# A change to a kernel

A Trainium2 kernel in raw Bass. Each change is traced through the code before it is run; then its result is given, and at the end why.

## The inputs

From the reference program:

~~~python
D_MODEL = 1024
BATCH = 1
SEQ = 1024
DEPTH = 1
N_MEM = 256
A_HEADS = 4
A_HEAD_DIM = 64
A_V_DIM = 2 * A_HEAD_DIM
B_GROUPS = ((128, 1), (512, 4), (2048, 16))
B_HEADS_PER_GROUP = 4
B_HEAD_DIM = 128
C_HEADS = 4
C_HEAD_DIM = 128
N_BRANCHES = 3
BRANCH_WIDTH = 512
D_FF = -(-8 * D_MODEL // (3 * 256)) * 256
Q_BLOCK = 128
EPS = 1e-6
ALIBI_MAX_BIAS = 8.0
A_QK_COLS = A_HEADS * 2 * A_HEAD_DIM
A_V_COLS = A_HEADS * A_V_DIM
B_COLS = len(B_GROUPS) * B_HEADS_PER_GROUP * B_HEAD_DIM
C_Q_COLS = C_HEADS * C_HEAD_DIM
IN_SIZES = (A_QK_COLS, A_QK_COLS, A_V_COLS, B_COLS, B_COLS, B_COLS, C_Q_COLS)
D_IN = sum(IN_SIZES)
DEPTH_2 = 2
MEM_LEN = 256
HEAD_DIM = 64
N_MIX_HEADS = D_MODEL // HEAD_DIM
N_MEM_HEADS = 4
N_TOK_HEADS = N_MIX_HEADS - N_MEM_HEADS
TOK_WIDTH = N_TOK_HEADS * HEAD_DIM
MEM_WIDTH = N_MEM_HEADS * HEAD_DIM
MIX_WIDTH = TOK_WIDTH + MEM_WIDTH
Q_LORA = 384
KV_LORA = 256
QK_NOPE = 64
QK_ROPE = 32
V_DIM = HEAD_DIM
QK_DIM = QK_NOPE + QK_ROPE
CONV_W = 4
def setup_inputs(seed=0):
    out = dict(first_inputs(seed))
    for name, value in second_inputs(seed + 1).items():
        if name != "x":
            out[name + "_2"] = value
    return out
def setup_inputs(seed=0):
    import zlib
    import numpy as np
    out = dict(_drawn_inputs(seed))
    spreads = {}
    factors = {'norm_mix': 3.367,
     'b_gate': 8.0,
     'a_q_norm': 5.952,
     'a_k_norm': 6.366,
     'a_lambda_k1': 8.0,
     'a_lambda_q2': 8.0,
     'a_subln': 6.578,
     'b_q_norm': 8.0,
     'b_k_norm': 8.0,
     'mem_norm': 8.0,
     'c_q_norm': 8.0,
     'c_k_norm': 8.0,
     'norm_ffn': 3.95,
     'mem_2': 3.108,
     'mla_q_norm_2': 8.0,
     'mla_w_uq_2': 2.713,
     'mla_kv_norm_2': 8.0,
     'lru_conv_b_2': 6.271,
     'lru_b_rgate_2': 64.0,
     'lru_b_igate_2': 64.0,
     'w_mem_kv_2': 2.995,
     'ln_g_2': 3.972,
     'ln_b_2': 3.506}
    for name, (base, spread) in spreads.items():
        noise = np.random.default_rng([zlib.crc32(name.encode()), seed]).standard_normal(out[name].shape)
        drawn = base * np.exp(spread * noise) if base else spread * noise
        out[name] = __import__('jax').numpy.asarray(drawn.astype(out[name].dtype))
    for name, factor in factors.items():
        out[name] = (out[name] * factor).astype(out[name].dtype)
    return out
~~~

## The kernel

This version passes the check below. Parts that the changes do not touch are left out, as marked.

~~~python
import math
from contextlib import ExitStack
import numpy as np
import concourse.bass as bass
from concourse import mybir
from concourse.alu_op_type import AluOpType as ALU
F = mybir.dt.float32
R = mybir.dt.float32r
I32 = mybir.dt.int32
ACT = mybir.ActivationFunctionType
AX = mybir.AxisListType
T = 1024
EPS = 1e-6
LAMBDA_INIT = 0.8 - 0.6 * math.exp(-0.3 * 0)
ALPHA = 4.0 ** 0.25
NEG = -1e30
A_TAB = 385
B_TAB = (256, 384, 384)
A_SLOPES = [2.0 ** (-2.0 * (h + 1)) for h in range(4)]
A_FILL = ((0, 8, 11), (8, 8, 12), (16, 8, 12), (24, 8, 8))
GATE_ORDER = (0, 2, 1)
# ... lines 22 to 28 stand in the diff
def weight_plan():
    plan, extra = [], {}
    def add(*parts):
        plan.append(list(parts))
    for c in range(4):
        add(("w_mem_kv", 0, 8, [(256 * c, 256)]))
    for c in range(2):
        add(("w_in", 0, 8, [(6144 + 256 * c, 256)]))
    for part in ("qk0", "v0", "qk1", "qk2", "v2", "qk3"):
        h = int(part[-1])
        if part[0] == "v":
            add(("w_in", 0, 8, [(1024 + 128 * h, 256)]))
        else:
            add(("w_in", 0, 8, [(128 * h, 128), (512 + 128 * h, 128)]))
    def heads_b(g, j):
        o = (g * 4 + j) * 128
        add(("w_in", 0, 8, [(1536 + o, 128), (3072 + o, 128)]))
    heads_b(0, 0)
    for j in range(4):
        heads_b(1, j)
        if j == 0:
            add(("w_in", 0, 8, [(4608, 256)]))
        heads_b(2, j)
        add(("w_in", 0, 8, [(4608 + (4 + j) * 128, 128), (4608 + (8 + j) * 128, 128)]))
        if j < 3:
            heads_b(0, j + 1)
        if j == 1:
            add(("w_in", 0, 8, [(4608 + 256, 256)]))
    for g in GATE_ORDER:
        for d in range(8):
            add(("w_gate", 0, 8, [(g * 1024 + d * 128, 128)]), ("w_branch", g * 512, 4, [(d * 128, 128)]))
    for c in range(4):
        if c % 2:
            extra[len(plan)] = c // 2
        add(("w_out", c % 2 * 512, 4, [(c // 2 * 512, 512)]))
    f0 = 0
    for nf in FFN_PARTS:
        for f in range(f0, f0 + nf):
            add(("w_ffn_gate", 0, 8, [(f * 128, 128)]), ("w_ffn_up", 0, 8, [(f * 128, 128)]))
# ... lines 68 to 82 left out
    for c in range(4):
        if c >= 2:
            extra[len(plan)] = c - 2
        add(("w_out_2", c % 2 * 512, 4, [(c // 2 * 512, 512)]))
# ... lines 87 to 90 left out
    for c in range(4):
        if c >= 2:
            extra[len(plan)] = c - 2
        add(("w_out_2", 1024 + c % 2 * 512, 4, [(c // 2 * 512, 512)]))
# ... lines 95 to 98 left out
def col_layout():
    at = 0
    for name, n in (("a_q_norm", 1), ("a_k_norm", 1), ("a_subln", 1), ("b_q_norm", 1), ("b_k_norm", 1),
                    ("c_q_norm", 1), ("c_k_norm", 1), ("b_gate", 24), ("lam", 256), ("q_norm", 384),
                    ("kv_norm", 256), ("conv_w", 24), ("conv_b", 6), ("b_r", 6), ("b_i", 6), ("lru_lam", 6),
# ... lines 104 to 113 left out
        self.full, self.read, self.before = (filled, use), (drained, use), (drained, use - 1)
# ... lines 115 to 140 left out
        self.e, self.seen, self.step, self.steps, self.last = e, {}, step, 0, (step, 0)
    def wait_ge(self, sem, value):
        if self.seen.get(sem.name, 0) < value:
            self.seen[sem.name] = value
            self.e.wait_ge(sem, value)
# ... lines 146 to 148 left out
    def sig(self, signal):
        self.last = signal
        return signal[0]
    def inner(self):
        self.steps += 1
        self.last = (self.step, self.steps)
        return self.step
def build(nc, d):
# ... lines 157 to 162 left out
    with ctx:
# ... lines 164 to 168 left out
        def signal(name, by=1):
            counted[name] = counted.get(name, 0) + by
            return (semaphore(name), counted[name])
        work = []
        def emit(kind, r=None):
            work.append((kind, r))
        BASE = 16512
        KB = 1024
# ... lines 177 to 207 left out
        def col(name, i=0, n=None):
            o, m = COLS[name]
            return cols[:, o + i:o + i + (m if n is None else n)]
        def load(name, dst, src, *after):
            r = Rec()
            r.dst, r.src, r.after, r.landed = dst, src, flat(*after), signal("ld_" + name, 16)
            emit("load", r)
            return r.landed
# ... lines 216 to 242 left out
        def w_split():
# ... lines 244 to 250 left out
            by_pool = i >= POOL_FROM and plan[i][0][0] in POOL_SPLITS or \
                (*plan[i][0][:2], plan[i][0][3][0][0]) in POOL_ROWS
# ... lines 253 to 342 left out
        t_ident = load("ident", ident[:, :], d["ident"])
# ... lines 344 to 354 left out
        def row_T(src, t, ready, dst=None, unmix=False):
# ... lines 356 to 361 left out
            for q0 in range(0, nk, 4):
                nb = min(4, nk - q0)
                r = Rec()
                r.src, r.nb, r.ready, r.place = src[:, q0 * 128:(q0 + nb) * 128], nb, flat(ready), TB.take()
                r.hi, r.lo = hi_t[:, q0:q0 + nb, cut], lo_t[:, q0:q0 + nb, cut]
# ... lines 367 to 377 left out
        t_m = [load(f"mem{t}", min_[t][:, :], d["mem"][t * 128:(t + 1) * 128, :]) for t in range(2)]
        t_gbm = load("gbm", gbm[:, :], d["mem_norm_b"])
        w_load()
        t_cols = load("cols", cols[:, :], d["cols"])
        t_x = {t: load(f"x{t}", xin[t][:, :], mixed_rows(d["x"], t)) for t in range(2)}
        t_gb1 = load("gb1", gb1[:, :], d["norm_mix_b"])
        w_load()
        t_x.update({t: load(f"x{t}", xin[t][:, :], mixed_rows(d["x"], t)) for t in range(2, 8)})
# ... lines 386 to 497 left out
        def evac(place, dsts, *free):
            r = Rec()
            r.place, r.dsts, r.free = place, dsts, flat(*free)
            emit("evac", r)
            return place.read
        class Att:
# ... lines 504 to 508 left out
            def scores(self, *us):
# ... lines 510 to 515 left out
                jobs = [(u, comp) for u in us for comp in u.comps]
# ... lines 517 to 520 left out
            def scored(self, jobs):
                mxs = [u.kept[0] if u.kept else stat(len(comp.pieces)) for u, comp in jobs]
                at_ = [comp.col for _, comp in jobs]
                for p in range(len(jobs[0][1].pieces)):
                    g = Rec()
                    g.parts = []
                    for x, (u, comp) in enumerate(jobs):
                        q, rhs, bias = comp.pieces[p]
                        r = Rec()
                        r.u, r.place, r.bias = u, self.sb.take(), bias
                        r.blocks = list(zip(q, rhs)) if isinstance(q, list) else [(q, rhs)]
# ... lines 532 to 539 left out
                for x, (u, comp) in enumerate(jobs):
                    mx, r = mxs[x], g.parts[x]
                    np_ = mx.shape[-1]
                    x_ = Rec()
                    x_.u, x_.e, x_.scored, x_.mx = u, u.E[:, comp.col:at_[x]], r.place.read, mx
                    if u.kept:
                        x_.den = u.kept[1]
                    elif not self.paired:
                        x_.den = stat(1)
                    elif u.mate:
                        x_.den = u.mate.den2[:, 1:2]
                    else:
                        u.den2 = stat(2)
                        x_.den = u.den2[:, 0:1]
                    x_.nm = mx if np_ == 1 else stat(1)
                    if np_ > 1:
                        x_.scored = signal("row_max")
                    x_.many = np_ > 1
                    x_.done = signal("exp")
                    emit("exp", x_)
                    u.dens.append(x_.den)
                    u.exps.append(x_.done)
# ... lines 562 to 578 left out
            def probs(self, u):
# ... lines 580 to 583 left out
                for q0 in range(0, nb, step):
                    r = Rec()
                    r.u, r.q0, r.k, r.place, r.ready = u, q0, min(step, nb - q0), TB.take(), u.e_ready
# ... lines 587 to 606 left out
            def steps(self, units, lag_t, fill=None, fill_n=0, lag_v=1):
                n = len(units)
                for i in range(n + lag_t + lag_v + 1):
                    qk_early()
                    unit = lambda k: units[k] if 0 <= k < n else None
                    last = unit(i - lag_t - lag_v)
# ... lines 613 to 616 left out
                    scored = [unit(i)]
                    if self.together and self.paired:
                        scored = [unit(i), unit(i + 1)] if i % 2 == 0 else [None]
                    turns = [stage(*us) for stage, us in ((self.scores, scored), (self.probs, [unit(i - lag_t)]), (self.combine, [unit(i - 1)])) if us[0]]
# ... lines 621 to 630 left out
                    valued = unit(i - lag_t - lag_v)
# ... lines 632 to 636 left out
                    last = unit(i - lag_t - lag_v - 1)
# ... lines 638 to 642 left out
        def unit(comps, ready, scale, nblk, ew, V, post, finish, btok=None, vready=(), v_at=None):
            u = Rec()
            u.comps, u.ready, u.scale, u.nblk, u.ew, u.V = comps, ready, scale, nblk, ew, V
            u.post, u.finish, u.btok, u.vready, u.v_at = post, finish, flat(btok), list(vready), v_at
            u.ocol, u.mate, u.begin, u.after, u.later, u.oT_free, u.og = 0, None, None, None, None, [], None
            u.kept, u.scored, u.cuts = None, None, [(128 * k, 128) for k in range(nblk)]
            return u
        def comp(col_, pieces):
            c = Rec()
            c.col, c.pieces = col_, pieces
            return c
# ... lines 654 to 683 left out
        for c in range(2):
            ch = Chunk()
            def ev(t, p, c=c):
                qk_evac(t, p, 128, [(ckT[:, 2 * c + s, t * 128:(t + 1) * 128], col("c_k_norm"), None) for s in range(2)],
# ... lines 688 to 700 left out
        def projC(c):
            ch = Chunk()
            def ev(t, p):
                qk_evac(t, p, 128, [(cqT[:, 2 * c + s, t * 128:(t + 1) * 128], col("c_q_norm"), None) for s in range(2)],
# ... lines 705 to 712 left out
        t_tabA = load("tabA", atab[:, 0:4 * A_TAB], d["tabA"], mT[0].full, mT[1].full)
        t_outC = []
        units = []
        for h in range(4):
            for qt in range(8):
                u = unit([comp(0, [(cqT[:, h, qt * 128:(qt + 1) * 128], ckT[:, h, :], None)])],
                         lambda h=h: [fin_ck[3], fin_cq[7 if h < 2 else 15]], 128 ** -0.5, 2, 128,
                         [cV[:, k, h * 128:(h + 1) * 128] for k in range(2)], post_plain, fin_T, vready=[fin_cv[-1]])
                u.oT = coT[:, h, qt * 128:(qt + 1) * 128]
# ... lines 722 to 748 left out
        def projA(h):
            ch = Chunk()
            def ev(t, p):
                cut = slice(t * 128, (t + 1) * 128)
                qk_evac(t, p, 64, [(aq[h % 2][:, cut], aq_gain[:, h:h + 1], lambda: a_scored(h - 2)),
                                   (ak[h % 2][:, cut], col("a_k_norm"), None)],
# ... lines 755 to 774 left out
        def projB(g, j):
            ch = Chunk()
            def ev(t, p):
# ... lines 778 to 781 left out
                qk_evac(t, p, 128, [(dst[0], col("b_q_norm"), lambda: heads_free(g, j)), (dst[1], col("b_k_norm"), lambda: heads_free(g, j))],
# ... lines 783 to 848 left out
        def key_order(qt):
            r, i = qt // 2, qt % 2
            return [(r + m) % 4 for m in range(4)], [A_TAB * m + 129 - 128 * i - (r + m >= 4) for m in range(4)]
        for h in range(4):
            for qt in range(8):
                q, k, tb = aq[h % 2], ak[h % 2], atab
                res, at_ = key_order(qt)
                cut = slice(qt * 128, (qt + 1) * 128)
                comps = []
                for c in range(2):
                    half = slice(64 * c, 64 * c + 64)
                    pieces = []
                    for p in (0, 2):
                        step = at_[p + 1] - at_[p]
                        bias = tb[:, at_[p]:at_[p] + 2 * step].rearrange("p (g c) -> p g c", g=2)[:, :, 0:256]
                        pieces.append(([q[half, cut]] * 2, [k[half, 256 * x:256 * x + 256] for x in res[p:p + 2]], bias))
                    comps.append(comp(T * c, pieces))
                u = unit(comps, lambda h=h: [a_fin[h], t_tabA], A_SLOPES[h], 8, 128,
                         [aV[h % 3][:, 2 * x + y, :] for x in res for y in range(2)], post_norm, fin_T,
                         v_at=lambda h=h: a_vfin[h // 2])
                u.oT, u.og, u.oT_free = aoT[:, qt * 128:(qt + 1) * 128], subln8, oA_free[qt // 4]
                a_units.append(u)
                if qt % 4 == 3:
                    u.after = lambda fin, h=h, hf=qt // 4: store_half(h, hf, fin)
# ... lines 873 to 894 left out
        def gates():
            for g in GATE_ORDER:
                first = g == GATE_ORDER[0]
                def split_out():
                    for c in range(4):
                        r = Rec()
                        r.src, r.hi, r.lo = orw[:, c, :], ohi[:, c, :], olo[:, c, :]
                        r.free = flat(gm["load"][c // 2], b_read, gm["branch"])
# ... lines 903 to 905 left out
                    if g != GATE_ORDER[-1]:
                        nxt = GATE_ORDER[GATE_ORDER.index(g) + 1]
                        gm["load"] = [load(f"out{nxt}", orw[:, c:c + 2, :], d["outs"][nxt][:, c:c + 2, :],
# ... lines 909 to 957 left out
        def near_stats(j):
            near_kept[j] = store("stat", d["stat"][j].rearrange("a (t p) -> p a t", p=128), n_stat[:, :, :],
                                 b_units[16 * j + 7].exps, scattered=True)
            far_at[j] = load("stat", n_far[:, :, :].rearrange("p a (i r) -> p a i r", i=2),
                             d["stat"][j].rearrange("a (i p r) -> p a i r", i=2, r=4), near_kept[j], b_wts.get((j - 1, 1)))
        def b_weights(j, i):
# ... lines 964 to 972 left out
            w_at[j, i] = load("bw", bW[:, :].rearrange("p (a s) -> p a s", a=2), d["bw"][j, i:i + 1].broadcast_to((128, 2, 512)), w_kept[-1],
# ... lines 974 to 989 left out
        def near_unit(j, t):
# ... lines 991 to 993 left out
            V = [v0[0:64, 1024:1152] if t == 0 else v0[:, 128 * t - 64:128 * t + 64],
                 v0[0:64, 1152:1280] if t == 7 else v0[:, 128 * t + 64:128 * t + 192]]
            u = unit([comp(0, [(bq[0][:, 128 * t:128 * t + 128], bk[0][:, k0:k1], btab[j % 2][:, o:o + k1 - k0])])],
# ... lines 997 to 1004 left out
        def far_unit(j, i, r):
# ... lines 1006 to 1008 left out
            u = unit([comp(0, [([bq[1][:, qc], bq[2][:, qc]], [bk[1][:, kc], bk[2][:, kc]], far)])],
# ... lines 1010 to 1022 left out
        def load_table(j):
            t_tab = load(f"tabB{j % 2}", btab[j % 2][:, :], d["tabB"][j], b_units[16 * j - 17].exps if j > 1 else a_done)
# ... lines 1025 to 1035 left out
        def b_fills():
# ... lines 1037 to 1056 left out
            gm["load"] = [load("out0", orw[:, 0:2, :], d["outs"][0][:, 0:2, :], t_outA, b_units[55].s_full)]
            for n in range(12):
                if n == 8:
                    gm["load"].append(load("out0", orw[:, 2:4, :], d["outs"][0][:, 2:4, :], t_outA, b_units[63].s_full))
# ... lines 1061 to 1074 left out
        t_x1 = {t: load(f"xb{t}", x1[:, t, :], mixed_rows(d["x"], t), osp, gm["branch"]) for t in range(8)}
# ... lines 1076 to 1082 left out
        def row_tiles(chunks, lhs, blocks, add, finish, by_block=False, eager=True):
            w_eager[0] = eager
            def some(t, p, cs_, todo, n):
                nk = 8 // len(cs_)
                for x, ch in enumerate(cs_):
# ... lines 1088 to 1136 left out
        t_gbf = load("gbf", gbf[:, :], d["norm_ffn_b"], mix_read)
# ... lines 1138 to 1173 left out
        for nf in FFN_PARTS:
# ... lines 1175 to 1202 left out
            if f0 < 22:
# ... lines 1204 to 1213 left out
                if f0 == 18:
                    m2r = rest("m2r", [8, 256], F, 32 * KB)
                    t_m2 = load("mem2", m2r[:, :, :], d["mem2T"], m)
# ... lines 1217 to 1256 left out
        cs = rest("cs", [8, 16], F, 84 * KB)
        sn = rest("sn", [8, 16], F, 84 * KB + 512)
# ... lines 1259 to 1263 left out
        t_pos = load("pos", pos[:, :], d["pos"], scr_free)
# ... lines 1265 to 1268 left out
        def z_row(t):
            rr = []
            for o, n, name in ((0, 384, "q_norm"), (384, 256, "kv_norm")):
# ... lines 1272 to 1274 left out
                r.out, r.gain, r.free = r.src, col(name), []
# ... lines 1276 to 1304 left out
        emit("kr")
# ... lines 1306 to 1312 left out
        def gate_half(ch, s, w0, hf, parts, *free):
# ... lines 1314 to 1316 left out
            for a, b in zip(parts, parts[1:]):
# ... lines 1318 to 1341 left out
        def inh(name, shape, dtype, off):
            assert off + 4 * int(np.prod(shape)) <= 64 * KB
            return at(name, shape, dtype, H + off)
        mq = inh("mq", [8, 192], F, 0)
        mqT = [[inh(f"mqT{z_}{s}", [T], F, (6 + 8 * z_ + 4 * s) * KB) for s in range(2)] for z_ in range(2)]
        mkT = [[inh(f"mkT{z_}{s}", [T], F, (22 + 8 * z_ + 4 * s) * KB) for s in range(2)] for z_ in range(2)]
        mV = [inh(f"mV{i}", [8, 128], F, (38 + 4 * i) * KB) for i in range(2)] + [rest("mV2", [8, 128], F, 72 * KB)]
        mE = [inh(f"mE{i}", [T], F, (46 + 4 * i) * KB) for i in range(2)] + [rest("mE2", [T], F, 76 * KB)]
# ... lines 1350 to 1352 left out
        nE = [inh(f"nE{i}", [256], F, (46 + i) * KB) for i in range(4)]
        nPT = [inh(f"nPT{i}", [256], F, (54 + i) * KB) for i in range(4)]
        mPT = [inh(f"mPT{i}", [T], F, (54 + 4 * i) * KB) for i in range(2)] + [rest("mPT2", [T], F, 80 * KB)]
        mO = [inh(f"mO{i}", [128], F, 62 * KB + 512 * i) for i in range(2)]
        def post_pair(self, u):
            u.g_ready = flat(g_tok[u.strip])
            emit("pair_mul", u)
            u.fin = u.v_place.read
        def pair_units(qt, strip, make):
            us = []
            for s in range(2):
                u = make(s)
                u.strip = strip
                u.gate = gT[:, strip, qt * 128:(qt + 1) * 128]
                if s:
                    u.mate = us[0]
                us.append(u)
            return us
        def mem_units(kvl, *ready):
            us = []
            for p in range(2):
                for qt in range(8):
                    us += pair_units(qt, 6 + p, lambda s: unit(
                        [comp(0, [(qm[64 * s:64 * s + 64, p, qt * 128:(qt + 1) * 128], kvl[64 * s:64 * s + 64, 0, p, :], None)])],
                        lambda: list(ready), 64 ** -0.5, 2, 64,
                        [kvl[:, 1, k, (2 * p + s) * 64:(2 * p + s) * 64 + 64] for k in range(2)], post_pair, None,
                        vready=ready))
            return us
        mem_us = mem_units(kv[0], kv_tok[0], qm_tok)
        attG = Att([x[:, :] for x in gE], [x[:, :] for x in gPT], [x[:, :] for x in gO], SB2, OB2, together=True, paired=True)
        for s_ in (attG.E, attG.PT, attG.O):
            s_.free = [[z_last, kr_done] for _ in s_.bufs]
        attG.run(mem_us[:24], lag_t=2, lag_v=2, fill=first_gates(), fill_n=1)
        u = mem_us[23]
        for m in gate_strips(2, (0, 8), u.fin, u.v_full, u.exps[-1], u.s_full):
            pass
        h_free = [m]
        attN = Att([x[:, :] for x in nE], [x[:, :] for x in nPT], [x[:, :] for x in mO], SB2, OB2, together=True, paired=True)
        for s_ in (attN.E, attN.PT, attN.O):
            s_.free = [list(h_free) for _ in s_.bufs]
        pairs, n_done = [], []
        def kr_turns():
# ... lines 1395 to 1401 stand in the diff
            return flat(h_free, pairs[p - 2][-1].s_full if p >= 2 else None)
        def set_v(p):
# ... lines 1404 to 1411 stand in the diff
            qpair = (chi[:, 0:3, :], clo[:, 0:3, :])
            cpair = (chi[:, 3:5, :], clo[:, 3:5, :])
            for t0 in range(0, 8, 2):
                b = DB.take()
                for t in (t0, t0 + 1):
                    mm3(b, b.ps[:, (t - t0) * 192:(t - t0) * 192 + 192], views(qpair, sl(t * 128, 128)),
                        views(ch.part(0), slice(0, 192)), 3, ch.split, c_ready[0], last=t > t0)
# ... lines 1419 to 1427 stand in the diff
                evac(b, [(mkT[z_][s][0:64, cut], b.ps[64 * s:64 * s + 64, :]) for s in range(2)], set_q(p))
                yield
            for s in range(2):
                for t0 in (0, 4):
                    q = Rec()
                    q.place, q.rotated, q.free = DB.take(), r.done, set_q(p)
                    q.src = [mq[:, t0 + j, s * 96:s * 96 + 96] for j in range(4)]
                    q.dst = mqT[z_][s][0:96, t0 * 128:t0 * 128 + 512]
                    emit("mq_turn", q)
                    yield
            q_turned[0] = [q.place.full]
            p_fin[p] = q.place.read
            for t0 in range(0, 8 if p % 2 == 0 else 0, 2):
                b = DB.take()
                for t in (t0, t0 + 1):
                    m = mm3(b, b.ps[:, (t - t0) * 256:(t - t0 + 1) * 256], views(cpair, sl(t * 128, 128)),
                            views(ch.part(2), slice(0, 256)), 2, ch.split, last=t > t0)
                bv = b.ps[:, :].rearrange("p (t c) -> p t c", t=2)
                p_vfin[p] = p_vfin[p + 1] = evac(
                    b, [(mV[(p + x_) % 3][:, t0:t0 + 2, :], bv[:, :, 128 * x_:128 * x_ + 128]) for x_ in range(2)], set_v(p))
                yield
            ch.done(m)
        proj0, kr_places = proj(0), []
        def first_proj():
            for n in range(4):
                yield next(proj0)
            for place in kr_turns():
                kr_places.append(place)
# ... lines 1456 to 1466 stand in the diff
            s_.free = [[h_free, n_done] for _ in s_.bufs]
        for p in range(6):
            us = []
            for qt in (7, 6, 5, 4, 3, 2, 1, 0):
                def make(s, p=p, qt=qt):
                    z_ = p % 2
                    pieces = []
                    for k0 in range(0, qt + 1, 4):
                        n = min(4, qt + 1 - k0)
# ... lines 1476 to 1482 stand in the diff
            pairs.append(us)
        def fills_m():
            for p in range(1, 6):
                for n in range(1 if p % 2 == 0 else 3):
                    yield
                yield from proj(p)
                for n in range(1 if p % 2 == 0 else 3):
                    yield
        us = [u for pair in pairs for u in pair]
        y_rows = {}
        def y_split(hf, ks, free_of):
            for k in ks:
                y_rows[k, hf] = split_half(gT, 0.5 / ALPHA, k, hf, free_of(k))
        m_steps = attM.steps(us, lag_t=2, fill=fills_m(), fill_n=1, lag_v=2)
        for i, _ in enumerate(m_steps):
            if i - len(us) in (0, 1, 2):
                y_split(0, [i - len(us)], lambda k: [pairs[k][-1].fin, us[-1].s_full, pairs[4][-1].v_full, q_turned[0]])
        c_dead = us[-1].v_full
        m_fin = us[-1].fin
        w_eager[0] = False
        DB = DB_ALL
        lng = rest("lng", [T], F, 64 * KB)
        lnb = rest("lnb", [T], F, 68 * KB)
        lsq = rest("lsq", [T], F, 16 * KB)
        lcen = rest("lcen", [T], F, 20 * KB)
        def out_ln(layer, res, t_res, made, free, after):
            order = (0, 1, 2, 3, 4, 6, 7, 5)
            t_g = load(f"lng{layer}", lng[:, :], d["ln_g_b"][layer], free)
            t_b = load(f"lnb{layer}", lnb[:, :], d["ln_b_b"][layer], free)
            chunks = four_chunks()
            chunks[0]()
            read = lambda *ks: [y_rows[k, hf] for k in ks for hf in range(2)]
            open_extra(f"ln{layer}", 0, 72 * KB, 80 * KB, free)
            y_split(1, (0, 1, 2, 3), made)
            open_extra(f"ln{layer}", 1, 0, 8 * KB, read(0, 1, 2, 3))
            y_split(1, (6, 7, 4, 5), made)
            sums = {}
            def add(t, j, p):
# ... lines 1521 to 1541 left out
        t_rx2 = {t: load(f"x2b{t}", x1b[:, t, :], d["x2"][t * 128:(t + 1) * 128, :], x2_free(), c_dead) for t in range(8)}
        h_free = [us[-1].v_full, us[-1].fin]
# ... lines 1544 to 1549 left out
        made_of = lambda k: [mem_us[-1].fin if k > 5 else pairs[k][-1].fin, h_free]
# ... lines 1551 to 1555 left out
        for hf in range(2):
# ... lines 1557 to 1576 left out
        t_lw = load("lruw", lw[:, :, :, :], d["lruw"], free1, ln_tok[7])
        t_kv1b = load("kv1b", kv[0][:, :, :, :], d["kv1"], t_kv1, o2_last)
# ... lines 1579 to 1583 left out
        attL = Att([x[:, :] for x in lE] + [col("q_norm", 0, 256)], [x[:, :] for x in lPT] + [col("lam"), col("q_norm", 256, 256)],
# ... lines 1585 to 1605 left out
        y_made = lambda k: [mem_us[-1].fin if k > 5 else g_tok[k], h_free]
# ... lines 1607 to 1609 left out
        for s in range(6):
# ... lines 1611 to 1634 left out
            if s == 5:
                h_free = [m]
# ... lines 1637 to 1662 left out
        t_rh1 = {t: load(f"h1b{t}", x1b[:, t, :], d["h1"][:, t, :], h1_st[7], l_dead) for t in range(8)}
# ... lines 1664 to 1672 left out
        def _(e):
            w = Waits(e, None)
            for kind, r in work:
# ... lines 1676 to 1678 left out
                elif kind == "load":
# ... lines 1680 to 1687 left out
        def _(e):
# ... lines 1689 to 1704 left out
            for kind, r in work:
# ... lines 1706 to 1739 left out
                elif kind == "prob":
                    w.wait_ge(*r.place.before)
                    w.wait_each(r.ready)
                    for j, (o, n) in enumerate(r.u.cuts[r.q0:r.q0 + r.k]):
# ... lines 1744 to 1774 left out
                elif kind == "kr_turn":
                    w.wait_ge(*r.place.before)
                    w.wait_ge(*r.rotated)
                    turn(r.place, [kr96[:, r.q0 + j, :] for j in range(4)], 96).then_inc(r.place.full[0], 1)
# ... lines 1779 to 1788 left out
        def _(e):
            w = Waits(e, semaphore("act_step"))
            for kind, r in work:
# ... lines 1792 to 1823 left out
                elif kind == "evac":
                    w.wait_ge(*r.place.full)
                    w.wait_each(r.free)
                    for x, (dst, src) in enumerate(r.dsts):
                        w.wait_ge(*w.last)
                        a = e.activation(dst, src, ACT.Copy)
                        a.then_inc(w.sig(r.place.read) if x == len(r.dsts) - 1 else w.inner(), 1)
# ... lines 1831 to 1840 left out
                elif kind == "prob" and not r.by_dve:
# ... lines 1842 to 1844 left out
                    dst = r.u.PT[:, r.q0 * 128:(r.q0 + r.k) * 128]
# ... lines 1846 to 1872 left out
                    w.wait_ge(*r.diff)
                    e.activation(r.w[1], r.w[1], ACT.Exp).then_inc(w.sig(r.ratio), 1)
                elif kind == "gate_tanh":
                    w.wait_ge(*w.last)
                    w.wait_ge(*r.gate.full)
                    w.wait_each(r.t_free)
                    e.activation(r.t[:, :], r.gate.ps[:, :], ACT.Tanh, scale=0.5, bias=r.bias).then_inc(w.sig(r.gate.read), 1)
                elif kind == "rows_split":
                    w.wait_ge(*w.last)
                    w.wait_each(r.free)
                    e.activation(r.hi, r.src, ACT.Copy, scale=r.scale).then_inc(w.sig(r.hi_done), 1)
                elif kind == "silu":
                    w.wait_ge(*w.last)
                    w.wait_ge(*r.gate.full)
                    w.wait_each(r.t_free)
                    e.activation(r.t[:, :], r.gate.ps[:, :], ACT.Tanh, scale=0.5).then_inc(w.sig(r.tanh), 1)
                    w.wait_ge(*w.last)
                    w.wait_ge(*r.up.read)
                    w.wait_each(r.f_free)
                    e.activation(r.hi, r.t[:, :], ACT.Copy, scale=0.5).then_inc(w.sig(r.hi_done), 1)
                elif kind == "m2_split":
                    w.wait_ge(*w.last)
                    w.wait_ge(*t_m2)
                    e.activation(m2h[:, :, :], m2r[:, :, :], ACT.Copy).then_inc(w.sig(m2_hi), 1)
                elif kind == "rope":
                    w.wait_ge(*w.last)
                    w.wait_ge(*ang_done)
                    w.wait_each(rope_free)
                    e.activation(sn[:, :, :], rt[2][:, :, :], ACT.Sin).then_inc(w.inner(), 1)
                    w.wait_ge(*w.last)
                    e.activation(cs[:, :, :], rt[3][:, :, :], ACT.Sin).then_inc(w.sig(t_rope), 1)
                elif kind == "gate_strip":
                    w.wait_ge(*w.last)
                    w.wait_ge(*r.place.full)
                    w.wait_each(r.free)
                    e.activation(r.o, r.place.ps[:, :], ACT.Tanh, scale=0.5).then_inc(w.sig(r.tanh), 1)
                elif kind == "kr_turn":
                    w.wait_ge(*r.place.full)
                    w.wait_each(r.free)
# ... lines 1912 to 1918 stand in the diff
                    w.wait_each(r.free)
                    e.activation(r.dst, r.place.ps[0:96, :], ACT.Copy).then_inc(w.sig(r.place.read), 1)
                elif kind == "ln_stats":
                    w.wait_ge(*w.last)
                    w.wait_ge(*r.mean)
                    w.wait_each(r.free)
                    e.activation(lsq[:, :], r.r, ACT.Square, bias=r.sum0, accum_out=r.ss).then_inc(w.sig(r.summed), 1)
                elif kind == "lru_small":
                    w.wait_ge(*w.last)
                    w.wait_ge(*lz_ab)
                    e.activation(ex, ab, ACT.Exp, scale=-1.0).then_inc(w.sig(lz_ex), 1)
                elif kind == "lru_gate":
                    w.wait_ge(*w.last)
                    w.wait_ge(*r.place.full)
                    w.wait_each(r.free)
                    w.wait_ge(*t_lm)
                    e.activation(r.dst, r.place.ps[:, :], ACT.Tanh, scale=0.5, bias=r.bias).then_inc(w.sig(r.place.read), 1)
                elif kind == "decay_exp":
                    s = slice(r.s, r.s + 1)
                    w.wait_ge(*w.last)
                    w.wait_ge(*t_lm)
                    e.activation(av[:, :], rg[:, :], ACT.Exp, scale=ab[:, s], bias=ab[:, s]).then_inc(w.sig(r.a_done), 1)
                    w.wait_ge(*w.last)
                    e.activation(tv[:, :], rg[:, :], ACT.Tanh, scale=lm[:, s], bias=lm[:, s]).then_inc(w.sig(r.t_done), 1)
                elif kind == "decay_root":
                    w.wait_ge(*w.last)
                    e.activation(tv[:, :], tv[:, :], ACT.Sqrt, scale=0.25).then_inc(w.sig(r.root), 1)
        @block.vector
        def _(e):
            w = Waits(e, semaphore("dve_step"))
            def inner(make):
                w.wait_ge(*w.last)
                make().then_inc(w.inner(), 1)
            def lo_of(r, src):
                e.tensor_tensor(r.lo, src, r.hi.bitcast(F), ALU.subtract).then_inc(w.sig(r.lo_done), 1)
            def rotate(x1_, x2_, o1, o2, w1_, w2_, done):
                for out, a, b in ((w1_[0], x1_, cs), (w1_[1], x2_, sn), (w2_[0], x1_, sn), (w2_[1], x2_, cs)):
                    w.wait_ge(*w.last)
                    e.tensor_tensor(out, a, b[:, :, :], ALU.mult).then_inc(w.inner(), 1)
                w.wait_ge(*w.last)
                e.tensor_tensor(o1, w1_[0], w1_[1], ALU.subtract).then_inc(w.inner(), 1)
                w.wait_ge(*w.last)
                e.tensor_tensor(o2, w2_[0], w2_[1], ALU.add).then_inc(w.sig(done) if done else w.inner(), 1)
            def angles():
# ... lines 1963 to 1965 left out
                pb = posf[:, :].rearrange("p (t o) -> p t o", o=1).broadcast_to((128, 8, 16))
                fb = col("inv_freq").rearrange("p (o c) -> p o c", o=1).broadcast_to((128, 8, 16))
# ... lines 1968 to 1972 left out
                for out, shift in ((rt[2][:, :, :], 0.0), (rt[3][:, :, :], 0.25)):
                    inner(lambda: e.tensor_scalar(k, a, 1.0 / (2.0 * math.pi), shift, ALU.mult, ALU.add))
                    inner(lambda: e.tensor_scalar(k, k, MAGIC, None, ALU.add))
                    inner(lambda: e.tensor_scalar(k, k, MAGIC, None, ALU.subtract))
                    for c_, src in zip(TWO_PI_PARTS, (a, out, out)):
                        inner(lambda: e.scalar_tensor_tensor(out, k, -c_, src, ALU.mult, ALU.add))
                    if shift:
                        inner(lambda: e.tensor_scalar(out, out, 0.5 * math.pi, None, ALU.add))
# ... lines 1981 to 1983 left out
            def lru_consts():
                w.wait_each(lru_free)
                inner(lambda: e.tensor_scalar(lm, col("lru_lam"), -1.0, None, ALU.mult))
                w.wait_ge(*w.last)
                e.tensor_tensor(ab, lm, col("lru_lam"), ALU.max).then_inc(w.sig(lz_ab), 1)
# ... lines 1989 to 2001 left out
                inner(lambda: e.tensor_scalar(ex, col("b_r"), 0.5, None, ALU.mult))
                inner(lambda: e.tensor_scalar(zq, col("b_i"), 0.5, None, ALU.mult))
# ... lines 2004 to 2009 left out
            for kind, r in work:
# ... lines 2011 to 2019 left out
                elif kind == "row_T":
# ... lines 2021 to 2023 left out
                    e.tensor_tensor(r.lo, pv, r.hi.bitcast(F), ALU.subtract).then_inc(w.sig(r.place.read), 1)
                elif kind == "small":
                    lv = [col("lam", 64 * i, 64) for i in range(4)]
# ... lines 2027 to 2033 left out
                    inner(lambda: e.tensor_tensor(nlam, lsum[:, 3:4], lsum[:, 2:3], ALU.subtract))
                    inner(lambda: e.tensor_scalar(nlam, nlam, -LAMBDA_INIT, None, ALU.add))
                    for h, slope in enumerate(A_SLOPES):
                        inner(lambda: e.tensor_scalar(aq_gain[:, h:h + 1], col("a_q_norm"), 0.125 / slope, None, ALU.mult))
                    inner(lambda: e.tensor_scalar(subln8, col("a_subln"), 1.0 - LAMBDA_INIT, None, ALU.mult))
                    w.wait_ge(*w.last)
                    e.tensor_scalar(hb_gate, col("b_gate"), 0.5, None, ALU.mult).then_inc(w.sig(t_small), 1)
# ... lines 2041 to 2049 left out
                elif kind == "qk_scale":
                    n3 = r.nb.rearrange("p (s c) -> p s c", c=r.dh)
                    bc = r.ss.rearrange("p (s o) -> p s o", o=1).broadcast_to((128, r.nseg, r.dh))
# ... lines 2053 to 2074 left out
                elif kind == "r_spread":
# ... lines 2076 to 2080 left out
                    both = r.mate.den2.rearrange("p (s o) -> p s o", o=1).broadcast_to((128, 2, 64))
# ... lines 2082 to 2094 left out
                elif kind == "prob" and r.by_dve:
# ... lines 2096 to 2098 left out
                    dst = r.u.PT[:, r.q0 * 128:(r.q0 + r.k) * 128]
# ... lines 2100 to 2112 left out
                elif kind == "b_weights":
                    (nm, ns), (fm, fs), (wn, wf) = r.near, r.far, r.w
                    w.wait_each(r.ready)
                    inner(lambda: e.tensor_tensor(wf, nm, fm, ALU.subtract))
# ... lines 2117 to 2139 left out
                    w.wait_each(r.mix_free)
                    out = r.mix if r.first else t
                    e.scalar_tensor_tensor(out, t, 1.0, b, ALU.add, ALU.mult).then_inc(w.sig(r.branch.read), 1)
                    if not r.first:
                        w.wait_ge(*w.last)
                        e.tensor_tensor(r.mix, r.mix, t, ALU.add).then_inc(w.sig(r.mixed), 1)
                elif kind == "rows_split":
                    w.wait_ge(*w.last)
                    w.wait_ge(*r.hi_done)
                    x = e.scalar_tensor_tensor(r.lo, r.src, r.scale, r.hi.bitcast(F), ALU.mult, ALU.subtract)
                    x.then_inc(w.sig(r.lo_done), 1)
                elif kind == "row_add":
                    w.wait_ge(*w.last)
                    w.wait_ge(*r.place.full)
                    w.wait_each(r.before)
                    e.tensor_tensor(r.o, r.place.ps[:, :], r.o, ALU.add).then_inc(w.sig(r.place.read), 1)
                elif kind == "silu":
                    t, g, b = r.t[:, :], r.gate, r.up
                    w.wait_ge(*w.last)
                    w.wait_ge(*r.tanh)
                    e.scalar_tensor_tensor(t, t, 1.0, g.ps[:, :], ALU.add, ALU.mult).then_inc(w.sig(g.read), 1)
                    w.wait_ge(*w.last)
                    w.wait_ge(*b.full)
                    e.tensor_tensor(t, t, b.ps[:, :], ALU.mult).then_inc(w.sig(b.read), 1)
                    w.wait_ge(*w.last)
                    w.wait_ge(*r.hi_done)
                    x = e.scalar_tensor_tensor(r.lo, t, 0.5, r.hi.bitcast(F), ALU.mult, ALU.subtract)
                    x.then_inc(w.sig(r.lo_done), 1)
                elif kind == "m2_split":
                    w.wait_ge(*w.last)
                    w.wait_ge(*m2_hi)
                    e.tensor_tensor(m2l[:, :, :], m2r[:, :, :], m2h[:, :, :].bitcast(F), ALU.subtract).then_inc(w.sig(m2_lo), 1)
                elif kind == "rope":
                    angles()
                elif kind == "kr":
                    w.wait_ge(*z_all)
                    w.wait_ge(*t_rope)
                    w.wait_ge(*kr_set)
                    t = [x[:, :, :] for x in rt]
# ... lines 2179 to 2187 stand in the diff
                    e.scalar_tensor_tensor(r.o, r.o, 1.0, r.place.ps[:, :], ALU.add, ALU.mult).then_inc(w.sig(r.place.read), 1)
                elif kind == "pair_mul":
                    w.wait_ge(*w.last)
                    w.wait_ge(*r.v_place.full)
                    w.wait_each(r.g_ready)
                    inner(lambda: e.tensor_tensor(r.gate, r.v_place.ps[:, 128:256], r.gate, ALU.mult))
                    w.wait_ge(*w.last)
                    e.tensor_tensor(r.gate, r.v_place.ps[:, 0:128], r.gate, ALU.mult).then_inc(w.sig(r.v_place.read), 1)
                elif kind == "ln_add":
                    w.wait_ge(*w.last)
                    w.wait_ge(*r.place.full)
                    w.wait_ge(*r.before)
                    x = e.tensor_tensor_reduce(out=r.o, in0=r.place.ps[:, :], in1=r.o, scale=ALPHA, scalar=0.0,
                                               op0=ALU.add, op1=ALU.add, accum_out=r.sum)
                    x.then_inc(w.sig(r.place.read), 1)
                elif kind == "ln_stats":
                    w.wait_ge(*w.last)
                    x = e.tensor_scalar(r.sum0, r.sum0, r.sum1, -1.0 / T, ALU.add, ALU.mult)
                    x.then_inc(w.sig(r.mean), 1)
                    w.wait_each(r.loaded)
                    w.wait_each(r.free)
                    inner(lambda: e.scalar_tensor_tensor(lcen[:, :], r.r, r.sum0, r.g, ALU.add, ALU.mult))
                elif kind == "ln_apply":
                    w.wait_ge(*r.rstd)
                    w.wait_ge(*w.last)
                    e.scalar_tensor_tensor(r.r, lcen[:, :], r.ss, r.b, ALU.mult, ALU.add).then_inc(w.sig(r.done), 1)
                elif kind == "lru_small":
                    lru_consts()
                elif kind == "lru_pad":
                    pad_up()
                elif kind == "conv":
                    s, o = r.s, xc[:, r.cut]
                    w.wait_ge(*w.last)
                    w.wait_ge(*r.up_ready)
                    e.tensor_scalar(o, up[:, r.at:r.at + 512], col("conv_w", 4 * s, 1), col("conv_b", s, 1),
                                    ALU.mult, ALU.add).then_inc(w.inner(), 1)
                    for k in range(1, 4):
                        w.wait_ge(*w.last)
                        x = e.scalar_tensor_tensor(o, up[:, r.at + k:r.at + k + 512], col("conv_w", 4 * s + k, 1), o, ALU.mult, ALU.add)
# ... lines 2227 to 2241 left out
        def _(e):
            w = Waits(e, semaphore("pool_step"))
            for kind, r in work:
                if kind == "half_neg":
                    e.memset(half_neg, -0.5).then_inc(w.sig(t_hn), 1)
                elif kind == "w_split" and r.by_pool:
# ... lines 2248 to 2252 left out
                    e.tensor_tensor(r.lo, r.raw, r.hi.bitcast(F), ALU.subtract).then_inc(w.sig(r.lo_done), 1)
# ... lines 2254 to 2261 left out
                elif kind == "kr":
# ... lines 2263 to 2265 left out
def tables():
# ... lines 2267 to 2271 left out
    for j in range(4):
        row = []
        for g in range(3):
# ... lines 2275 to 2282 left out
            row.append(np.where(ok, -sb[g, j] * np.abs(dd) * math.sqrt(128.0), NEG))
        tab_b.append(np.concatenate(row, axis=1))
# ... lines 2285 to 2287 left out
def kernel(**inputs):
# ... lines 2289 to 2291 left out
    mats = {
# ... lines 2293 to 2296 left out
        "w_out_2": a["w_out_2"].reshape(2048, 1024), "lru_w_in_2": a["lru_w_in_2"][0],
# ... lines 2298 to 2304 left out
        stream.append(np.concatenate(row, axis=1).reshape(-1))
    rows = lambda v: np.broadcast_to(v.reshape(1, -1), (128, v.size))
    feat = lambda v: v.reshape(-1, 128).T
    vec = {
# ... lines 2309 to 2312 left out
        "lam": rows(np.concatenate([a["a_lambda_q1"], a["a_lambda_k1"], a["a_lambda_q2"], a["a_lambda_k2"]], axis=1)),
        "q_norm": rows(a["mla_q_norm_2"]), "kv_norm": rows(a["mla_kv_norm_2"]),
# ... lines 2315 to 2325 left out
    arrays = {
# ... lines 2327 to 2330 left out
        "ln_g_b": np.broadcast_to(a["ln_g_2"][:, None, :], (2, 128, 1024)),
        "ln_b_b": np.broadcast_to(a["ln_b_2"][:, None, :], (2, 128, 1024)),
# ... lines 2333 to 2344 left out
~~~

## The check

Each version is built for the chip and then run in the instruction-level simulator with its race detector on. The run must end, and the outputs must be finite and agree with the reference within bounds. A version can fail by a data race, a semaphore race, a deadlock, NaN or inf, wrong values, a read of memory that it has not written, or a refusal by the build. The simulator fills memory that was never written with NaN and refuses most reads of bytes that still belong to an earlier tile. The race detector takes semaphore waits and drains, with what follows from them, as order. Queue order serves between TensorE's matmuls and transposes, except in the row-tile case below; on another engine it does not order a compute instruction's write after an earlier compute instruction's read, whatever the distance. It also counts as data races, when nothing orders them, two engines on one PSUM bank and 32-partition quadrant, reads included; two matmuls from different row tiles of one tiling mode into one bank and quadrant; and two Pool instructions in which different Q7 cores both read or both write the same 16 partitions, the cores being counted from each operand's start partition. A wait on an engine's compute instruction covers its earlier compute instructions. Most reads of SBUF or PSUM bytes last written under another tensor's name are refused, padding included.

## Change 1, to the kernel above

~~~diff
--- before.py
+++ after.py
@@ -22,7 +22,7 @@
 SPLIT_PARTS = 2
 POOL_PARTS = 4
 POOL_FROM = 5
-POOL_ROWS = (("w_out_2", 1024, 0), ("w_out_2", 1536, 0), ("w_out_2", 1024, 512))
+POOL_ROWS = (("w_out_2", 0, 0), ("w_out_2", 512, 0), ("w_out_2", 1024, 0), ("w_out_2", 1536, 0), ("w_out_2", 1024, 512))
 POOL_SPLITS = ("w_in", "mla_w_uq_2", "lru_w_in_2")
 FFN_PARTS = (2, 4, 4, 4, 4, 4)
 TWO_PI_PARTS = (6.28125, 0.0019340515136718750, 1.2556351e-06)
@@ -1395,7 +1395,7 @@
             for q0 in (0, 4):
                 r = Rec()
                 r.q0, r.place, r.free, r.rotated = q0, TB.take(), flat(h_free), kr_done
-                r.dsts = [mkT[z_][s][64:96, q0 * 128:q0 * 128 + 512] for z_ in range(2) for s in range(2)]
+                r.dsts = [mkT[0][s][64:96, q0 * 128:q0 * 128 + 512] for s in range(2)]
                 emit("kr_turn", r)
                 yield r.place
         def set_q(p):
@@ -1404,8 +1404,9 @@
             return flat(h_free, pairs[p - 2][-1].v_full if p >= 2 else n_done)
         q_turned = [h_free]
         p_fin, p_vfin = {}, {}
-        rt2 = [col("lam", 128 * i, 128).rearrange("p (t c) -> p t c", c=16) for i in range(2)] + \
-              [inh(f"rt2_{i}", [8, 16], F, 63 * KB + 512 * i)[:, :, :] for i in (0, 1)]
+        rt2 = [x.rearrange("p (t s c) -> p t s c", s=2, c=16) for x in
+               (col("lam"), col("q_norm", 0, 256), col("kv_norm"), inh("rt2", [256], F, 63 * KB)[:, :])]
+        per_head = lambda x: x[:, :, :].rearrange("p t (o c) -> p t o c", o=1).broadcast_to((128, 8, 2, 16))
         def proj(p):
             z_ = p % 2
             ch = Chunk()
@@ -1419,9 +1420,12 @@
                 q_read = evac(b, [(mq[:, t0:t0 + 2, :], b.ps[:, 0:384].rearrange("p (t c) -> p t c", t=2))], q_turned[0])
                 yield
             r = Rec()
-            r.read, r.done = q_read, signal("q_rotated")
+            r.read = q_read
             emit("q_rotate", r)
             for hf in range(2):
+                if hf:
+                    r.done = signal("q_rotated")
+                    emit("q_rotated", r)
                 cut = slice(hf * 512, hf * 512 + 512)
                 b = DB.take()
                 m = mm3(b, b.ps[:, :], views(ch.part(1), slice(0, 128)), views(cpair, cut), 2, ch.split)
@@ -1456,11 +1460,12 @@
                 yield
                 yield next(proj0)
             kr_places.append(load("tabM", tabM[:, :], d["tabM"], place.full))
+            kr_places.append([load("kr", mkT[1][s][64:96, :], mkT[0][s][64:96, :], place.read, h_free) for s in range(2)])
             yield from proj0
         fill = first_proj()
         attN.run(mem_us[24:], lag_t=2, lag_v=2, fill=fill, fill_n=lambda i: 4 if i == 0 else 1)
         drain(fill)
-        kr_tok, t_tabM = kr_places[1].read, kr_places[2]
+        kr_tok, t_tabM = [kr_places[1].read, kr_places[3]], kr_places[2]
         n_done[:] = [mem_us[-1].v_full, mem_us[-1].fin, mem_us[-1].s_full]
         attM = Att([x[:, :] for x in mE], [x[:, :] for x in mPT], [x[:, :] for x in mO], SB2, OB2, paired=True)
         for s_ in (attM.E, attM.PT, attM.O):
@@ -1476,7 +1481,7 @@
                         last = k0 + n == qt + 1
                         pieces.append((mqT[z_][s][0:96, qt * 128:(qt + 1) * 128], mkT[z_][s][0:96, k0 * 128:(k0 + n) * 128],
                                        tabM[:, 512 - n * 128:512] if last else None))
-                    return unit([comp(0, pieces)], lambda: [p_fin[p], kr_tok], 1.0 / math.sqrt(96.0), qt + 1, 64,
+                    return unit([comp(0, pieces)], lambda: [p_fin[p], kr_tok[p % 2]], 1.0 / math.sqrt(96.0), qt + 1, 64,
                                 [mV[p % 3][:, k, 64 * s:64 * s + 64] for k in range(qt + 1)], post_pair, None,
                                 btok=t_tabM, v_at=lambda: p_vfin[p])
                 us += pair_units(qt, p, make)
@@ -1912,7 +1917,7 @@
                     for x, dst in enumerate(r.dsts):
                         w.wait_ge(*w.last)
                         a = e.activation(dst, r.place.ps[64:96, :], ACT.Copy)
-                        a.then_inc(w.sig(r.place.read) if x == 3 else w.inner(), 1)
+                        a.then_inc(w.sig(r.place.read) if x == 1 else w.inner(), 1)
                 elif kind == "mq_turn":
                     w.wait_ge(*w.last)
                     w.wait_ge(*r.place.full)
@@ -2179,9 +2184,16 @@
                     rotate(z[:, :, 640:656], z[:, :, 656:672], kr96[:, :, 64:80], kr96[:, :, 80:96], t[0:2], t[2:4], kr_done)
                 elif kind == "q_rotate":
                     w.wait_ge(*r.read)
-                    for s in range(2):
-                        a, b = mq[:, :, s * 96 + 64:s * 96 + 80], mq[:, :, s * 96 + 80:s * 96 + 96]
-                        rotate(a, b, a, b, rt2[0:2], rt2[2:4], r.done if s else None)
+                    a, b = [mq[:, :, :].rearrange("p t (s c) -> p t s c", s=2)[:, :, :, o:o + 16] for o in (64, 80)]
+                    for out, x_, cs_ in zip(rt2, (a, b, a, b), (cs, sn, sn, cs)):
+                        w.wait_ge(*w.last)
+                        e.tensor_tensor(out, x_, per_head(cs_), ALU.mult).then_inc(w.inner(), 1)
+                elif kind == "q_rotated":
+                    a, b = [mq[:, :, :].rearrange("p t (s c) -> p t s c", s=2)[:, :, :, o:o + 16] for o in (64, 80)]
+                    w.wait_ge(*w.last)
+                    e.tensor_tensor(a, rt2[0], rt2[1], ALU.subtract).then_inc(w.inner(), 1)
+                    w.wait_ge(*w.last)
+                    e.tensor_tensor(b, rt2[2], rt2[3], ALU.add).then_inc(w.sig(r.done), 1)
                 elif kind == "gate_strip":
                     w.wait_ge(*w.last)
                     w.wait_ge(*r.tanh)
~~~

### Trace

**Step 1. The hunks.**
- H1: `POOL_ROWS` gains `("w_out_2", 0, 0)` and `("w_out_2", 512, 0)`. It touches the choice of splitting engine for two weight chunks.
- H2: `kr_turn` writes only `mkT[0][s][64:96]`, so 2 destinations instead of 4.
- H3: `rt2` becomes four 256-element buffers: `lam`, `q_norm[0:256]`, `kv_norm` and `inh("rt2")` at 63 KB. `per_head` is new.
- H4: the rotation is emitted in two parts, and `r.done` is made at `hf == 1`.
- H5: two loads named `"kr"` copy `mkT[0]` rows 64:96 into `mkT[1]`; `kr_tok` becomes a list of two.
- H6: units wait on `kr_tok[p % 2]`.
- H7: the last-copy test becomes `x == 1`.
- H8: `q_rotate` is 4 multiplies, and `q_rotated` is one subtract and one add.

**Step 2. H1, the pool rows.** The key is `(*plan[i][0][:2], plan[i][0][3][0][0])`. The first `w_out_2` loop adds rows `c % 2 * 512` and columns `c // 2 * 512`: c=0 gives (0,0), c=1 gives (512,0), c=2 gives (0,512), c=3 gives (512,512). So c=0 and c=1 now match. Neither is in `extra`, which is set only for `c >= 2`. Does Pool receive an illegal operand? Its printed operation is `e.tensor_tensor(r.lo, r.raw, r.hi.bitcast(F), ALU.subtract)`, on weight staging rather than PSUM. The Trainium skill's GPSIMD page bars PSUM from that engine. The chunk (1024,0) already takes this branch with the same shape, 4 blocks of 512 columns. The part counts and slot waits stand in left-out lines, and nothing printed separates the new rows from it.

**Step 3. H2 and H7, the copies and their count.** `r.dsts` has s=0 and s=1, so x runs 0, 1. At x=0 the increment is `w.inner()`; at x=1 it is `w.sig(r.place.read)`. That gives one `place.read` increment per `kr_turn`. Had the test stayed at 3, the token would never have come; it moved to 1, so the count agrees. For q0=0 the columns are 0:512, for q0=4 they are 512:1024: all 1024 columns of rows 64:96 in `mkT[0]` get written.

**Step 4. H5, list indices.** The generator takes 4 yields of `proj0`, then for each of two places appends it, yields and advances `proj0`. The `tabM` append stands outside that loop, so it is index 2 and the list is index 3. `kr_tok = [kr_places[1].read, kr_places[3]]` picks the second place and the list. `drain(fill)` precedes the line, so all four exist.

**Step 5. H5, does the DMA read finished bytes?** `place` after the loop is the second one. The load waits `place.read`, which the last ACT copy signals. ACT copies chain by `w.wait_ge(*w.last)`, so the first place's copies are covered too. Source and destination are F tensors of [32, 1024] under their own names, and both have partition in dim 0. The destination bytes at 30 to 38 KB belonged to earlier users of the region; `h_free` is passed in the load's waits, as `r.free` did for the old ACT copies. `evac` into `mkT[1][s][0:64]` by `proj(1)` touches other partitions. No overlap remains.

**Step 6. H5, one semaphore for two DMAs.** `signal("ld_kr", 16)` is called twice, so the tokens are 16 and 32. The Trainium skill's DMA page warns that with two DMAs in flight on one semaphore, 16 can be filled by increments of both. Can a consumer act on a partial landing? The unit's ready list is `[p_fin[p], kr_tok[1]]`, and the list holds both tokens, so 32 is waited as well; only both complete transfers sum to 32. Data is safe. Could the wait for 16 alone count as a semaphore race? That depends on whether the issuing code orders loads of one name and how the tokens are flattened, both in left-out lines. The kernel also issues `load("out0", ...)` twice, for columns 0:2 and 2:4, with printed conditions `b_units[55].s_full` and `b_units[63].s_full` and no wait on the first load, and `split_out` waits on each token separately. That version passes, so the issuing code or the detector accepts the form there. A residual risk stays open.

**Step 7. H5, could the load queue block itself?** The new loads wait on `place.read` and `h_free`, both from work emitted earlier. Later weight loads queue behind them but serve later-emitted work. Since every wait points to an earlier emission, no cycle forms.

**Step 8. H6, readers of `mkT`.** p=0, 2, 4 use `mkT[0]` with the ACT token; p=1, 3, 5 use `mkT[1]` with the DMA tokens. The DMA's read of `mkT[0]` rows 64:96 meets no later writer before p=1 waits for it; later reuse of the region waits on `us[-1]`, a p=5 unit. Covered.

**Step 9. H3, space and owners of `rt2`.** 63 KB + 256·4 bytes is exactly 64 KB, so the `inh` assert holds. `mO` ends at 62 KB + 1024 = 63 KB. `lam` has 256, `kv_norm` 256 and `q_norm` 384 columns. Are the gains still needed? `z_row` reads `q_norm` and `kv_norm` with `gain = col(name)`; its scaling on DVE and `kr` are emitted before any `q_rotate`, whose writes follow by `w.last`. Later, `attL` takes `q_norm` and `lam` as buffers, which already marks them dead as gains. `kv_norm` has no later printed reader as a gain. The first `inh("rt2")` write follows `r.read`, whose first `evac` waits on `q_turned[0] = [h_free]`. Rows are written in full before being read.

**Step 10. H3 and `attL`.** Its ACT and DVE writes to `q_norm` now follow DVE rotation writes. `q_rotated` signals `r.done`; PE's `mq_turn` has `q.rotated = r.done`; ACT's `mq_turn` waits `place.full`. So ACT is behind the p=5 rotation before anything of `attL`, and DVE is in its own `w.last` chain.

**Step 11. H8, shapes and arithmetic.** `mq` is [8,192]; s=2, c=96 gives steps 192, 96, 1 and [128,8,2,16] after slicing at 64 and 80. `per_head` gives [128,8,2,16] with step 0 on the head. `rt2` buffers are 8·2·16 = 256. The skill's scalar-operand page gives `tensor_tensor` three 3-D patterns, with the partition count carried separately (SBUF page), so three free dims fit. The products are a·cs, b·sn, a·sn, b·cs; then a = p0 − p1 and b = p2 + p3. These equal `rotate`'s results, and in-place writes come after all four products. All starts are at partition 0.

**Step 12. H4, the gap between the halves.** Between `q_rotate` and `q_rotated` come the matmul and ACT `evac` of hf=0 and a yield, so attention work for DVE may intervene. Does it touch `rt2` or `mq`? `pair_mul` writes `r.gate`; the attention buffers lie at 46 to 63 KB; `mq` at 0 to 6 KB. `q_rotated` opens with `w.wait_ge(*w.last)`, covering the earlier multiplies. The wait on `r.read` remains ahead in the same queue. `r.done` is created at hf=1, before any `q.rotated` uses it. The next `proj`'s multiplies come after the prior add, by `w.last`.

**Step 13. Weighing.** No certain fault emerged. The riskiest new access is the DMA fill of `mkT[1][s][64:96]`; `place.read, h_free` closes its start and `kr_tok[p % 2]`, with 32 included, its readers. The leading residue is the shared `ld_kr` semaphore, then the unseen pool split lines. The forecast is a pass.

Verdict before the run: it passes the check (chance of passing: 80 in 100).

### Result

The version failed with a semaphore race.

~~~text
SemaphoreRace: PE (I-17004) waits for semaphore $211 s_ld_kr >= 16, which can be met by SP (I-659) (incremented it to 16) and also by SP (I-660) (incremented it to 32): on hardware the wait may pass after either.
~~~

## Trying a fix

Step 6 names the fault: I-659 and I-660 are the two unordered `"kr"` loads on `s_ld_kr`, and PE's I-17004 waits for 16 before 32. The repair must order the second increment after the first; chaining the loads does so without another semaphore.

~~~diff
--- before.py
+++ after.py
@@ -1461,5 +1461,6 @@
                 yield next(proj0)
             kr_places.append(load("tabM", tabM[:, :], d["tabM"], place.full))
-            kr_places.append([load("kr", mkT[1][s][64:96, :], mkT[0][s][64:96, :], place.read, h_free) for s in range(2)])
+            kr0 = load("kr", mkT[1][0][64:96, :], mkT[0][0][64:96, :], place.read, h_free)
+            kr_places.append([kr0, load("kr", mkT[1][1][64:96, :], mkT[0][1][64:96, :], place.read, h_free, kr0)])
             yield from proj0
         fill = first_proj()
~~~

The second load now waits for 16 on `s_ld_kr`, so its increment to 32 comes after the increment that PE's wait counted, and the wait for 16 has one meaning. The totals stay 16 and 32, and `kr_tok` keeps its list. SP waits only on its own earlier DMA, so no cycle appears. The remaining risk is a second fault hidden by this one, for instance in the Pool splits or the rotation buffers. Chance of passing: 85 in 100.

The patched version passed the check.

The run confirms that the chained loads clear the semaphore race; the patched version was not run on a chip. The patch cures the fault for the check with more order than needed, giving up the copies' overlap. "must order" is false: waiting for 32 alone, or two semaphores, would do. "before 32" is likely, from left-out lines. "SP waits only on its own earlier DMA" omits `place.read` and `h_free`.

## Why change 1 failed

The deciding rule is in the message: a wait that two unordered increments can meet is a race. The Trainium skill's DMA page supports it: completion is not FIFO per issuing engine. Before the change ACT wrote these rows of `mkT[1]`, and the wait was on `place.read`.

A chip is likely unharmed: the ready list also holds the full total, reached only when both copies have landed. That PE waits for it before its first read is likely; those waiting lines are not printed.

On a chip. Only the checker objects to this; by the code and the pages no harm to the result on a chip follows (not run).

The trace in hindsight. Step 6 found the place, closed data safety through the 32 and left the wait for 16 to "the issuing code or the detector accepts the form there", from `load("out0", ...)`. That comparison was never tested. The two `out0` loads carry different conditions, and what orders them was not established; the `kr` pair carried identical ones. The check names a wait that different increments can meet as a failure of its own, whatever a later wait covers. With `load` and the comprehension printed, 16 was likely such a wait: no argument of the second call referred to the first, and only the left-out issuing lines could have ordered the two.

Step 13 then ranked this as a residue and forecast a pass. Step 6's arithmetic, that 32 needs both transfers, stands, but answers a data race only. The patched version passed, so no other step hid a fault that this check finds. Step 12's "the attention buffers lie at 46 to 63 KB" is false as written: it leaves out `mE2` and `mPT2`, which `rest` places elsewhere.

To carry over. When a change issues two DMAs, or any two incrementing instructions, under one semaphore name, ask of each intermediate count waited for whether an increment that it does not count could meet it. For a `>=` wait, an increment ordered after the wait, or after the increments that the wait counted, is safe. A further wait for the full total protects the data but does not clear the semaphore race.
